# A change to a kernel

A Trainium2 kernel in Tile. Each change is traced through the code before it is run; then its result is given, and at the end why.

## The inputs

From the reference program:

~~~python
D_MODEL = 2048
BATCH = 1
SEQ = 512
DEPTH = 1
GRID_W = 64
CTX_LEN = 256
SSM_WIDTH = D_MODEL // 2
SSM_GROUP = 16
SSM_GROUPS = SSM_WIDTH // SSM_GROUP
SSM_STATE = 64
FFT_WIDTH = D_MODEL - SSM_WIDTH
FFT_GROUPS = 4
FFT_GROUP = FFT_WIDTH // FFT_GROUPS
N_BRANCH = 2
IN_WIDTH = SSM_WIDTH + FFT_WIDTH + N_BRANCH * D_MODEL
D_FF = 4 * D_MODEL
ALPHA = (2 * DEPTH) ** 0.25
BETA = (8 * DEPTH) ** -0.25
LN_EPS = 1e-5
DT_MIN = 1e-3
DT_MAX = 1e-1
POS_BASE = 10000.0
kernel_name = "hybrid_s5_fnet_dit_trunk"
_first_inputs = setup_inputs
_narrow_inputs = setup_inputs
~~~

The reference program's inputs, by name, type and shape:

~~~text
x: float32 [1, 512, 2048]
c: float32 [1, 2048]
ctx: float32 [1, 256, 2048]
c_ctx: float32 [2048]
w_mod: float32 [1, 2048, 12288]
b_mod: float32 [1, 12288]
w_in: float32 [1, 2048, 6144]
lam_re: float32 [1, 2, 64, 64]
lam_im: float32 [1, 2, 64, 64]
log_step: float32 [1, 2, 64]
ssm_b_re: float32 [1, 2, 64, 64, 16]
ssm_b_im: float32 [1, 2, 64, 64, 16]
ssm_c_re: float32 [1, 2, 64, 16, 64]
ssm_c_im: float32 [1, 2, 64, 16, 64]
d_skip: float32 [1, 1024]
w_glu: float32 [1, 1024, 1024]
w_ps: float32 [1, 1024, 2048]
w_pf: float32 [1, 1024, 2048]
w_o: float32 [1, 2048, 2048]
ln1_g: float32 [1, 2048]
ln1_b: float32 [1, 2048]
w_up: float32 [1, 2048, 8192]
w_down: float32 [1, 8192, 2048]
ln2_g: float32 [1, 2048]
ln2_b: float32 [1, 2048]
~~~

## The kernel

This version passes the check below. Parts that the changes do not touch are left out, as marked.

~~~python
import math
import numpy as np
import concourse.bass as bass
import concourse.tile as tile
from concourse import mybir
F32 = mybir.dt.float32
F32R = mybir.dt.float32r
I32 = mybir.dt.int32
AF = mybir.ActivationFunctionType
OP = mybir.AluOpType
D = 2048
T = 512
TC = 256
KT = D // 128
ALPHA = 2.0 ** 0.25
EPS = 1e-5
SL = 8
NJ, NJC = T // SL, TC // SL
NP = NJ + NJC
NDIR = (4, 2, 2, 2, 2, 2, 2, 2)
NF = 5 * NJ
def _consts():
# ... lines 23 to 50 left out
def layout(x, c, ctx, c_ctx, w_mod, b_mod, w_in, lam_re, lam_im, log_step, ssm_b_re, ssm_b_im,
           ssm_c_re, ssm_c_im, d_skip, w_glu, w_ps, w_pf, w_o, ln1_g, ln1_b, w_up, w_down, ln2_g, ln2_b):
    A = lambda v: np.asarray(v)
    C = np.ascontiguousarray
# ... lines 55 to 69 left out
    def narrow(w):
        n = w.shape[1] // 128
        return C(w.reshape(8, 128, n, 128).transpose(2, 1, 0, 3).reshape(n // 2, 2, 128, 1024)
                 .transpose(0, 2, 1, 3)).reshape(n // 2, 128, 2048)
# ... lines 74 to 84 left out
    def par(v):
        s = v.reshape(2, 16, 4, 64).transpose(3, 1, 0, 2).reshape(64, 128)
        p = v.reshape(2, 16, 2, 2, 64).transpose(3, 4, 1, 0, 2).reshape(128, 64)
        return C(np.concatenate([np.concatenate([s, s], 0), p], 1))
    o["lamr"], o["lami"] = par(lr), par(li)
    o["lstp"] = par(np.repeat(ls[:, :, None], 64, 2))
    def bc(a, b):
        v = np.concatenate([a, b], 0)
        return C(v.reshape(128, 2, 16, 4, 16).transpose(2, 0, 1, 3, 4)).reshape(16, 128, 128)
# ... lines 94 to 101 left out
class Stream:
    def __init__(self, nc, raw, hi, lo, nraw, ahead):
        self.nc, self.raw, self.hi, self.lo = nc, raw, hi, lo
        self.nraw, self.ahead = nraw, ahead
        self.units, self.jobs = [], []
        self.loaded, self.njob, self.nload = {}, 0, 0
        self.ready, self.low = [], [nc.vector]
        self.pins = set()
    def add(self, ap, cuts=None):
        u = len(self.units)
        self.units.append(ap)
        if cuts is None:
            w = ap.shape[1] // 2
            cuts = ((0, w), (w, w))
        for c, w in cuts:
            self.jobs.append((u, c, w))
    def plain(self, ap, f, hold=False):
        self.jobs.append((len(self.units), f, hold))
        self.units.append(ap)
    def load(self):
        u = self.nload
        self.nload += 1
        if u in self.loaded:
            return
        ap = self.units[u]
        t = self.raw.tile([128, 2048], F32, name="raw", tag="raw")
        w = ap.shape[-1] * (ap.shape[1] if len(ap.shape) == 3 else 1)
        d = t[:, :w]
        self.nc.sync.dma_start(d if len(ap.shape) == 2 else d.rearrange("p (a b) -> p a b", a=ap.shape[1]), ap)
        self.loaded[u] = t
    def fill(self, n=None):
        cur = self.jobs[self.njob][0] if self.njob < len(self.jobs) else len(self.units)
        while self.nload < min([len(self.units)] + [u + (n or self.nraw) for u in {cur} | self.pins]):
            self.load()
    def step(self):
# ... lines 137 to 141 left out
        else:
            r = self.loaded[u][:, c:c + w]
            h = self.hi.tile([128, 1024], F32R, name="whi", tag="whi")
            l = self.lo.tile([128, 1024], F32R, name="wlo", tag="wlo")
# ... lines 146 to 150 left out
    def pump(self):
        self.fill()
        if self.jobs[self.njob][0] in self.loaded and self.njob < len(self.jobs) and callable(self.jobs[self.njob][1]):
            self.step()
    def prepare(self):
        while self.njob < len(self.jobs) and len(self.ready) < 1 + self.ahead:
            c, hold = self.jobs[self.njob][1:]
            if callable(c) and hold:
                break
            self.step()
    def take(self):
        self.prepare()
        return self.ready.pop(0)
class Slots:
    def __init__(self):
        self.now, self.pe, self.post, self.gens = 0, {}, {}, []
    def later(self, k, f, pe=False):
        (self.pe if pe else self.post).setdefault(self.now + k, []).append(f)
    def gen(self, g, rate):
        f = [g, rate, 0.0]
        self.gens.append(f)
        return f
# ... lines 173 to 191 left out
    def flush(self, *gens):
        while any(g in self.gens for g in gens) or (not gens and (self.pe or self.post or self.gens)):
            self.run()
        if gens:
            self.settle()
    def settle(self):
        while self.pe or self.post:
            self.run()
def trunk(tc, I, out, dbg=None):
    nc = tc.nc
    V, S, G, P, Q = nc.vector, nc.scalar, nc.gpsimd, nc.tensor, nc.sync
    pools = []
    def pool(name, bufs=1, side="left", **k):
        p = tc.tile_pool(name=name, bufs=bufs, side=side, **k)
        h = p.__enter__()
        pools.append(p)
        return h, p
    def close(p):
        pools.remove(p)
        p.__exit__(None, None, None)
    ms = tc.manual_schedule()
    ms.__enter__()
    def show(name, ap):
        if dbg is not None and name in dbg:
            Q.dma_start(dbg[name], ap)
# ... lines 217 to 222 left out
    def mmps(name="mm"):
        return psum.tile([128, 512], F32, name=name, tag="mm", bufs=6)
    def axps(name="ax"):
        return psum.tile([128, 512], F32, name=name, tag="ax", bufs=2)
    def small(pl, w, name, bufs=2, dt=F32):
        return pl.tile([128, w], dt, name=name, tag=name, bufs=bufs)
    def const_in(name, shape):
        t = const.tile(shape, F32, name="c_" + name)
        Q.dma_start(t, I[name])
        return t
# ... lines 233 to 250 left out
    def bstats(z):
        st = const.tile([128, 4, 6], F32, name="bst", tag="bst", bufs=2)
        for k in range(4):
            V.bn_stats(st[:, k], z[:, k * 512:(k + 1) * 512])
        return st
    def moments(*stats):
        n = len(stats)
        mv = const.tile([128, 2, 2], F32, name="bmv", tag="bmv", bufs=2)
        for i, s_ in enumerate(stats):
            V.bn_aggr(mv[:, i], s_.rearrange("p a b -> p (a b)"))
        r = rsqrt(mv[:, :n, 1], n)
        nb = small(const, 2, "bnb")[:, :n]
        V.scalar_tensor_tensor(nb, mv[:, :n, 0], 0.125, r, op0=OP.mult, op1=OP.mult)
        V.tensor_scalar(r, r, -0.125, None, op0=OP.mult)
        m = [(r[:, i:i + 1], nb[:, i:i + 1]) for i in range(n)]
        return m if n > 1 else m[0]
    def mm3(ps, a, b, start, stop):
        (ah, al), (bh, bl) = a, b
        P.matmul(ps, ah, bh, start=start, stop=False)
        P.matmul(ps, ah, bl, start=False, stop=False)
        P.matmul(ps, al, bh, start=False, stop=stop)
    def transposes(src, alloc=axps):
        ps = alloc()
        for k in range(4):
            P.transpose(ps[:, k * 128:(k + 1) * 128], src[:, k * 128:(k + 1) * 128], ident)
        return ps
# ... lines 277 to 288 left out
    uT = uf.tile([128, 8, T], F32, name="uT")
    f1 = uf.tile([128, 2, 2, 256], F32, name="f1")
    st, st_p = pool("start")
    xn2 = st.tile([128, 8, T], F32, name="xn2")
    xnT = lambda k: uT[:, k] if k < 8 else xn2[:, k - 8]
    X = big.tile([128, 8, D], F32, name="X", tag="HM")
# ... lines 295 to 307 left out
    one01 = const.tile([128, 3], F32, name="one01")
# ... lines 309 to 311 left out
    modT = const.tile([128, 96], F32, name="modT")
    modC = const.tile([128, 32], F32, name="modC")
    mt = {}
    def mload(i):
        if i < 32:
            mt[i] = st.tile([128, 2048], F32, name="mraw", tag="mraw", bufs=3)
            Q.dma_start(mt[i], I["wmodh"][i // 4, i % 4])
    W = Stream(nc, rawp, hip, lop, 3, 2)
# ... lines 320 to 323 left out
    cc = const.tile([128, KT, 2], F32, name="cc")
    for i, src in enumerate((cT, ccT)):
        S.activation(cc[:, :, i], src, AF.Sigmoid)
        V.tensor_tensor(cc[:, :, i], cc[:, :, i], src, OP.mult)
# ... lines 328 to 330 left out
    def mstep(acc, w, col, first):
        if first:
            V.tensor_scalar(acc, w, col, None, op0=OP.mult)
        else:
            V.scalar_tensor_tensor(acc, w, col, acc, op0=OP.mult, op1=OP.add)
    class Mod:
        def __init__(self, q):
            self.q, self.ps, self.nd, self.accs = q, None, NDIR[q], []
        def add(self, lhs, rhs, last):
            first = self.ps is None
            if first:
                self.ps = axps("cols")
            P.matmul(self.ps[:2], lhs, rhs, start=first, stop=last)
        def unit(self, r):
# ... lines 345 to 348 left out
            for k in range(4):
# ... lines 350 to 354 left out
                if kt == 0:
                    self.accs = [st.tile([128, 512], F32, name=n, tag=n, bufs=2) for n in ("macl", "macc")]
# ... lines 357 to 359 left out
        def finish(self):
            for i, a in enumerate(self.accs):
                self.add(one01[:, i:i + 2], a, i == 1)
            self.row = st.tile([2, 512], F32, name="mrow", tag="mrow", bufs=1)
            S.activation(self.row, self.ps[:2], AF.Copy)
        def cols(self):
            ps = axps("mcol")
            for j in range(4):
                P.transpose(ps[:, 2 * j:2 * j + 2], self.row[:, j * 128:(j + 1) * 128], ident[:2, :2])
            pv = ps[:, :8].rearrange("p (s k v) -> p s k v", s=2, v=2)
            for i, dst in enumerate((modT, modC)):
                for s_ in range(2):
                    o = 16 * s_ + 2 * self.q
                    V.tensor_tensor(dst[:, o:o + 2], pv[:, s_, :, i], bmodT[:, o:o + 2], OP.add)
    def features(q):
        hs = []
        for k in (2 * q, 2 * q + 1):
            h = st.tile([128, T], F32, name="hr", tag="hr", bufs=2)
            S.activation(h, xnT(k), AF.Identity, scale=modT[:, 16 + k:17 + k], bias=modT[:, k:k + 1])
            S.activation(HM[:, 0, k], h, AF.Copy)
            hs.append(h)
        for k, h in zip((2 * q, 2 * q + 1), hs):
            V.tensor_tensor(HM[:, 1, k], h, HM[:, 0, k], OP.subtract)
    def part(q, i):
        wh, wl = W.take()
        for t in range(3):
            for kk in range(2):
                k = 2 * q + kk
                c = (2 * t + kk) * 128
                mm3(keep[3 * i + t], (wh[:, c:c + 128], wl[:, c:c + 128]), (HM[:, 0, k], HM[:, 1, k]), k == 0, k == KT - 1)
    md = Mod(0)
    pos = {}
    def xpos(tt):
        for c in range(2):
            pos[tt, c] = ps = mmps()
            P.matmul(ps, psel[:64, tt * 128:(tt + 1) * 128], ptab[:64, c * 512:(c + 1) * 512], start=True, stop=True)
# ... lines 396 to 409 left out
    def xturn(tt, both):
        for k4 in range(4):
            ps = transposes(xts[tt][:, k4 * 512:(k4 + 1) * 512], mmps)
            dst = (uT if k4 < 2 else xn2)[:, 4 * (k4 % 2):4 * (k4 % 2) + 4, tt * 128:(tt + 1) * 128]
            if both and k4 % 2:
                V.tensor_copy(dst, ps.rearrange("p (a b) -> p a b", a=4))
            else:
                S.activation(dst, ps.rearrange("p (a b) -> p a b", a=4), AF.Copy)
# ... lines 418 to 433 left out
    HM = big.tile([128, 2, KT, T], F32R, name="h", tag="HM")
# ... lines 435 to 462 left out
    sl = Slots()
    later = sl.later
    macc = {}
    def mod_units():
        for c in range(2, 6):
            for s_ in range(4):
                for r in range(4):
                    yield I["wmod"][c - 2, s_, r], lambda raw, u, c=c, s_=s_, r=r: mod_unit(raw, c, s_, r)
    def mod_unit(raw, c, s_, r):
        if r == 0:
            macc[0] = const.tile([128, 512], F32, name="macc", tag="macc", bufs=2)
# ... lines 474 to 478 left out
        def row():
            ps = axps()
            P.transpose(ps[:16, :128], modT[:, 16 * c:16 * c + 16], ident)
            def post():
                t = const.tile([16, 128], F32, name="mrow")
                S.activation(t, ps[:16, :128], AF.Copy)
                Q.dma_start(dM[c // 4], t)
            later(0, post)
        def pe():
            ps = axps()
            for j in range(4):
                P.matmul(ps[:, j:j + 1], acc[:, j * 128:(j + 1) * 128], ones, start=True, stop=True)
            later(0, lambda: V.tensor_tensor(modT[:, o:o + 4], ps[:, :4], bmodT[:, o:o + 4], OP.add))
            if c in (2, 5) and s_ == 3:
                later(2, row, pe=True)
        if r == 3:
            later(3, pe, pe=True)
    mu = mod_units()
    def queue(units, nmod=0):
        done = 0
        for i, (ap, cuts) in enumerate(units):
            W.add(ap, cuts)
            while done < (i + 1) * nmod // len(units):
                W.plain(*next(mu))
                done += 1
    whole = lambda n, us: [(I[n][u], None) for u in us]
    def product(nh, rhs, kts, n=T):
        ps = mmps()
        per = kts // nh
        for h in range(nh):
            wh, wl = W.take()
            def body():
                for k in range(per):
                    kt = h * per + k
                    mm3(ps[:, :n], (wh[:, k * 128:(k + 1) * 128], wl[:, k * 128:(k + 1) * 128]), rhs(kt),
                        kt == 0, kt == kts - 1)
            sl.run(body)
        return ps
    hrhs = lambda k: (HM[:, 0, k], HM[:, 1, k])
    ff, ff_p = pool("fft", side="left")
    CTt = ff.tile([128, 4, NF], F32, name="ctt")
    STt = ff.tile([128, 4, NF], F32, name="stt")
    Q.dma_start(CTt, I["ct"].rearrange("p (a b) -> p a b", a=4))
    Q.dma_start(STt, I["st"].rearrange("p (a b) -> p a b", a=4))
    NQ = ff.tile([128, 4, 128], F32, name="NQ")
    G.memset(NQ, 0.0)
    MIR = slice(255, 63, -1)
    NM = T - NF
    queue(whole("wi", range(2)), 2)
    for m in range(2):
        ps = product(2, hrhs, KT)
        later(0, lambda ps=ps, m=m: S.activation(uT[:, 6 + m], ps, AF.Copy))
    sl.settle()
    def context(tt):
        def f(raw, u):
            W.pins.add(u)
            r, nb = moments(bstats(raw))
            S.activation(raw, raw, AF.Identity, scale=r, bias=nb)
            def pe(k4):
                ps = transposes(raw[:, k4 * 512:(k4 + 1) * 512])
                if k4 == 3:
                    W.pins.remove(u)
                later(0, lambda: S.activation(xcT[:, 4 * k4:4 * k4 + 4, tt * 128:(tt + 1) * 128],
                                              ps.rearrange("p (a b) -> p a b", a=4), AF.Copy))
            for k4 in range(4):
                later(2 + k4 // 2, lambda k4=k4: pe(k4), pe=True)
        return f
    def cfeatures():
        for k in range(KT):
            t = cw.tile([128, TC], F32, name="hcr", tag="hcr", bufs=2)
            V.tensor_scalar(t, xcT[:, k], modC[:, 16 + k:17 + k], modC[:, k:k + 1], op0=OP.mult, op1=OP.add)
            S.activation(hc[:, 0, k], t, AF.Copy)
            V.tensor_tensor(hc[:, 1, k], t, hc[:, 0, k], OP.subtract)
            if k % 2:
                yield
# ... lines 554 to 565 left out
    def step1(g):
        XY = ff.tile([128, 4, 2, 128], F32, name="XY", tag="XY", bufs=2)
# ... lines 568 to 580 left out
    def step2(g, XY):
# ... lines 582 to 585 left out
        def evac():
            At = ff.tile([128, NF], F32, name="At", tag="At", bufs=1)
            S.activation(At, pa[:, :NF], AF.Copy)
            for i, (op, po) in enumerate(((OP.subtract, OP.add), (OP.add, OP.subtract))):
                r = ff.tile([128, T], F32, name="fr", tag="fr", bufs=2)
                V.tensor_tensor(r[:, NM:], At, pb[:, :NF], op)
                V.tensor_tensor(r[:, :NM], At[:, MIR], pb[:, MIR], po)
                Q.dma_start(pfs[2 * g + i], r)
        evac()
    box = {}
    def piece(g):
        nxt = step1(g + 1) if g < 3 else None
        step2(g, box.pop(g))
        box[g + 1] = nxt
    def last():
        pn = mmps()
        for tt in range(4):
            P.matmul(pn[:, :NF], NQ[:, tt], CTt[:, tt], start=tt == 0, stop=tt == 3)
        nqr = ff.tile([128, T], F32, name="nqr", tag="fr", bufs=2)
        S.activation(nqr[:, NM:], pn[:, :NF], AF.Copy)
        S.activation(nqr[:, :NM], pn[:, MIR], AF.Copy)
        for g in range(4):
            Q.dma_start(pfs[2 * g + 1, 32 * g:32 * g + 1], nqr[32 * g:32 * g + 1])
# ... lines 609 to 618 left out
    xcT = cx.tile([128, KT, TC], F32, name="xcT")
    hc = cx.tile([128, 2, KT, TC], F32R, name="hc")
    prmp, prm_p = pool("prm", side="right")
    prm = {n: prmp.tile([128, w], F32, name="f_" + n) for n, w in
# ... lines 623 to 625 left out
    def fexp(x, n):
        w = x.shape[1]
        mk = lambda nm, dt=F32: pp_.tile([128, w], dt, name=nm, tag=nm, bufs=1)
        k, r, p, i = mk("e_k"), mk("e_r"), mk("e_p"), mk("e_i", I32)
        o = pp_.tile([128, w], F32, name=n, tag=n, bufs=1)
        V.tensor_scalar(o, x, -110.0, 95.0, op0=OP.max, op1=OP.min)
        V.tensor_scalar(k, o, 1.0 / math.log(2.0), 12582912.0, op0=OP.mult, op1=OP.add)
        V.tensor_scalar(k, k, -12582912.0, None, op0=OP.add)
# ... lines 634 to 648 left out
    def cmul(eng, ore, oim, ar, ai, br, bi, t):
        eng.tensor_tensor(ore, ar, br, OP.mult)
        eng.tensor_tensor(t, ai, bi, OP.mult)
        eng.tensor_tensor(ore, ore, t, OP.subtract)
        eng.tensor_tensor(oim, ar, bi, OP.mult)
        eng.tensor_tensor(t, ai, br, OP.mult)
        eng.tensor_tensor(oim, oim, t, OP.add)
    def params():
        mk = lambda nm, w=192, tag=None: pp_.tile([128, w], F32, name=nm, tag=tag or nm, bufs=1)
# ... lines 658 to 660 left out
        pwt = pp_.tile([128, 16, 2, 72], F32, name="pwt")
# ... lines 662 to 673 left out
        for cc in (-6.28125, -1.93500518798828125e-3, -3.019915981956753e-7):
            V.scalar_tensor_tensor(an, k, cc, an, op0=OP.mult, op1=OP.add)
        V.tensor_scalar(an, an, 3.1415925, -3.1415925, op0=OP.min, op1=OP.max)
        S.activation(si, an, AF.Sin)
        S.activation(k, an, AF.Abs)
# ... lines 679 to 707 left out
        tp = pp_.tile([128, 16, 8, 4], F32, name="pw_t")
# ... lines 709 to 736 left out
    for m in range(8):
        ps = product(2, hrhs, KT)
        def evac(ps=ps, m=m):
            u = cw.tile([128, T], F32, name="usl", tag="usl", bufs=2)
            S.activation(u, ps, AF.Copy)
            S.dma_start(dUl[m], u)
        later(0, evac)
        if m == 4:
            fcf = sl.gen(cfeatures(), 1.5)
    sl.flush(fcf)
    W.low = [G]
    for m in range(8):
        ps = product(2, lambda k: (hc[:, 0, k], hc[:, 1, k]), KT, TC)
        def evac(ps=ps, m=m):
            u = cw.tile([128, T], F32, name="usl", tag="usl", bufs=2)
            S.activation(u[:, :TC], ps[:, :TC], AF.Copy)
            S.dma_start(dUc[m], u[:, :TC])
        later(0, evac)
    W.low = [V]
    sl.flush(fpar)
# ... lines 757 to 760 left out
    dsk = ss.tile([16, 64], F32, name="dsk")
    i16 = ss.tile([16, 16], F32, name="i16")
    Q.dma_start(dsk, I["dsk"])
    Q.dma_start(i16, I["i16"])
    def stages(gb, base):
        b, hh = divmod(gb, 2)
        g0 = 4 * gb
        o = {}
        at_ = lambda k, f, pe=False: later(max(base + k + 1, 0), f, pe)
        def load():
            o["bcs"] = ss.tile([128, 4, 2, 4, 16], F32, name="bcs", tag="bcs", bufs=1)
            Q.dma_start(o["bcs"].rearrange("p a b c d -> p (a b c d)"), I["bc"][gb])
            pk = ss.tile([128, 2, 72], F32, name="pkb", tag="pkb", bufs=3)
            Q.dma_start(pk, dPw[:, gb])
            for i, n in enumerate(("pr", "pi")):
                o[n] = pk[:, i].rearrange("p (d g n) -> p d g n", d=2, n=9)
            for n, t in prm.items():
                w = t.shape[1] // 16
                o[n] = t[:, w * gb:w * (gb + 1)].rearrange("p (d x) -> p d x", d=2)
        def loadu():
            U = o["U"] = ss.tile([128, 4, NP], F32, name="Ut", tag="Ut", bufs=3)
            for dst, src, n in ((U[:, :, :NJ], dUl, NJ), (U[:, :, NJ:], dUc, NJC)):
                Q.dma_start(dst, bass.AP(tensor=src.tensor, offset=src.offset + (b * 128 + 64 * hh) * SL * n,
                                         ap=[[n, 128], [16 * SL * n, 4], [1, n]]))
        def fbt():
            B1, B2, C1, C2 = (o["bcs"][:, i] for i in range(4))
            bt = o["bt"] = ss.tile([128, 2, 2, 4, 16], F32, name="bt", tag="bt", bufs=3)
            x1 = o["x1"] = ss.tile([128, 2, 2, 4, 16], F32, name="x1", tag="x1", bufs=2)
            t = ss.tile([128, 2, 4, 16], F32, name="btt", tag="btt", bufs=1)
            par = lambda n: o[n][:, :, :, None].to_broadcast([128, 2, 4, 16])
            V.tensor_tensor(bt[:, 0], par("cr"), B1, OP.mult)
            V.tensor_tensor(t, par("cis"), B2, OP.mult)
            V.tensor_tensor(bt[:, 0], bt[:, 0], t, OP.add)
            V.tensor_tensor(bt[:, 1], par("ncr"), B2, OP.mult)
            V.tensor_tensor(t, par("nci"), B1, OP.mult)
            V.tensor_tensor(bt[:, 1], bt[:, 1], t, OP.add)
            S.activation(x1[:, 0], C1, AF.Copy, scale=sgn)
            S.activation(x1[:, 1], C2, AF.Copy)
        def wop(e, dst, n, i, d):
            a = o[n][:, d]
            a = a[:, :, 0:SL] if d == 0 else a[:, :, 1:SL + 1]
            e.tensor_tensor(dst.rearrange("p g (c s) -> p g c s", s=SL),
                            a[:, :, None, :].to_broadcast([128, 4, 16, SL]),
                            o["bt"][:, i, d][:, :, :, None].to_broadcast([128, 4, 16, SL]), OP.mult)
        def vop(e, dst, n, i, d):
            e.tensor_tensor(dst.rearrange("p g (n c) -> p g n c", c=16),
                            o[n][:, d][:, :, :, None].to_broadcast([128, 4, 9, 16]),
                            o["x1"][:, i, d][:, :, None, :].to_broadcast([128, 4, 9, 16]), OP.mult)
        def wpool():
            o["wa"] = [ss.tile([128, 4, 128], F32, name="wa", tag="wa", bufs=3) for _ in range(2)]
            for d in range(2):
                wop(G, o["wa"][d], "pr", 0, d)
        def wdve(d):
            t = ss.tile([128, 4, 144], F32, name="tb", tag="tb", bufs=1)
            wop(V, t[:, :, :128], "pi", 1, d)
            V.tensor_tensor(o["wa"][d], o["wa"][d], t[:, :, :128], OP.add)
        def wtr(d):
            ps = axps()
            for g in range(4):
                P.transpose(ps[:, g * 128:(g + 1) * 128], o["wa"][d][:, g], ident)
            if d == 0:
                o["Wt"] = ss.tile([128, 2, 4, 128], F32, name="Wt", tag="Wt", bufs=1)
            later(0, lambda: S.activation(o["Wt"][:, d], ps.rearrange("p (a b) -> p a b", a=4), AF.Copy))
        def vpool():
            o["Vt"] = ss.tile([128, 2, 4, 144], F32, name="Vt", tag="Vt", bufs=3)
            for d in range(2):
                vop(G, o["Vt"][:, d], "pr", 0, d)
        def vdve(d):
            t = ss.tile([128, 4, 144], F32, name="tbv", tag="tb", bufs=1)
            vop(V, t, "pi", 1, d)
            V.tensor_tensor(o["Vt"][:, d], o["Vt"][:, d], t, OP.subtract)
        def pmat(h):
            if h == 0:
                o["Ps"] = ss.tile([16, 4, 240], F32, name="Ps", tag="Ps", bufs=1)
                o["ds"] = ss.tile([16, 4, 16], F32, name="ds", tag="ds", bufs=1)
            Ps, ds = o["Ps"], o["ds"]
            ps = axps()
            for i in range(2):
                g = 2 * h + i
                P.matmul(ps[:16, i * 256:i * 256 + 128], o["bt"][:, 0, 0, g], o["Vt"][:, 0, g, 0:128], start=True, stop=True)
                P.matmul(ps[:16, i * 256 + 128:i * 256 + 256], o["bt"][:, 0, 1, g], o["Vt"][:, 1, g, 16:144], start=True, stop=True)
            pv = ps[:16].rearrange("p (g d n) -> p g d n", g=2, d=2)
            def post():
                gs = slice(2 * h, 2 * h + 2)
                S.activation(Ps[:, gs, 112:240], pv[:, :, 0], AF.Copy)
                S.activation(Ps[:, gs, 0:112], pv[:, :, 1, 0:112], AF.Copy)
                V.tensor_tensor(ds[:, gs], i16[:, None, :].to_broadcast([16, 2, 16]),
                                dsk[:, g0 + 2 * h:g0 + 2 * h + 2, None].to_broadcast([16, 2, 16]), OP.mult)
                V.tensor_tensor(ds[:, gs], ds[:, gs], pv[:, :, 1, 112:128], OP.add)
                V.tensor_tensor(Ps[:, gs, 112:128], Ps[:, gs, 112:128], ds[:, gs], OP.add)
            later(0, post)
        def pstore():
            S.dma_start(dP[gb], o["Ps"].rearrange("p a b -> p (a b)"))
        def tload():
            o["Tt"] = ss.tile([128, 4, 128], F32, name="Tt", tag="Tt", bufs=1)
            for g in range(4):
                Q.dma_start(o["Tt"][:, g], bass.AP(tensor=dP.tensor, offset=dP.offset + gb * 16 * 960 + g * 240,
                                                   ap=[[960, 16], [16, SL], [1, 128]]))
        def etab(part):
            dg = lambda t: t.rearrange("p (d g) n -> p d g n", d=2)
            if part == 0:
                o["Er"] = ss.tile([128, 4, NP], F32, name="Er", tag="Er", bufs=2)
                o["Ei"] = ss.tile([128, 4, NP], F32, name="Ei", tag="Ei", bufs=2)
                G.memset(o["Er"][:, :, 0:1], 1.0)
                G.memset(o["Ei"][:, :, 0:1], 0.0)
                G.tensor_copy(dg(o["Er"])[:, :, :, 1], o["c8"])
                G.tensor_copy(dg(o["Ei"])[:, :, :, 1], o["s8"])
            Er, Ei = o["Er"], o["Ei"]
            Et = ss.tile([128, 4, 32], F32, name="Et", tag="Et", bufs=1)
            for n in ((2, 4, 8, 16), (32,), (64,))[part]:
                h = n // 2
                cmul(G, Er[:, :, n:n + 1], Ei[:, :, n:n + 1], Er[:, :, h:h + 1], Ei[:, :, h:h + 1],
                     Er[:, :, h:h + 1], Ei[:, :, h:h + 1], Et[:, :, 0:1])
                w = min(n, NP - n) - 1
                br, bi = (e[:, :, n:n + 1].to_broadcast([128, 4, w]) for e in (Er, Ei))
                cmul(G, Er[:, :, n + 1:n + 1 + w], Ei[:, :, n + 1:n + 1 + w], Er[:, :, 1:1 + w], Ei[:, :, 1:1 + w],
                     br, bi, Et[:, :, :w])
        def drive(d):
            ps = axps()
            for g in range(4):
                P.matmul(ps[:, g * NP:(g + 1) * NP], o["Wt"][:, d, g], o["U"][:, g], start=True, stop=True)
            pv = ps[:, :4 * NP].rearrange("p (a b n) -> p a b n", a=2, b=2)
            if d == 0:
                o["re"] = ss.tile([128, 2, 2, NP], F32, name="re", tag="re", bufs=2)
                o["im"] = ss.tile([128, 2, 2, NP], F32, name="im", tag="im", bufs=2)
            def post():
                for i, n in ((0, "re"), (1, "im")):
                    for par in range(2):
                        src = pv[64 * i:64 * i + 64, :, par]
                        dst = o[n][64 * par:64 * par + 64, d]
                        if d == 0:
                            S.activation(dst[:, :, NJC:], src[:, :, :NJ], AF.Copy)
                            S.activation(dst[:, :, :NJC], src[:, :, NJ:], AF.Copy)
                        else:
                            S.activation(dst, src[:, :, ::-1], AF.Copy)
            later(0, post)
        fl = lambda t: t.rearrange("p d g n -> p (d g) n")
        def rot(i):
            re, im = fl(o["re"]), fl(o["im"])
            n = ("vr", "vi")[i]
            v = o[n] = ss.tile([128, 4, NP], F32, name=n, tag=n, bufs=1)
            t = ss.tile([128, 4, NP], F32, name="vt", tag="vt", bufs=1)
            x, y, op = ((re, im, OP.add), (im, re, OP.subtract))[i]
            V.tensor_tensor(v, x, o["Er"], OP.mult)
            V.tensor_tensor(t, y, o["Ei"], OP.mult)
            V.tensor_tensor(v, v, t, op)
        def scan():
            for n, v in (("re", "vr"), ("im", "vi")):
                h = fl(o[n])
                for k in range(4):
                    V.tensor_tensor_scan(h[:, k], o["r8"][:, k // 2, k % 2:k % 2 + 1].to_broadcast([128, NP]),
                                         o[v][:, k], 0.0, OP.mult, OP.add)
        def back(i):
            s_ = slice(NJC - 1, NP - 1)
            hr, hi = fl(o["re"]), fl(o["im"])
            if i == 0:
                o["Hs"] = ss.tile([128, 2, 4, NJ], F32, name="Hs", tag="Hs", bufs=1)
            pa, pb, op = ((hr, hi, OP.subtract), (hi, hr, OP.add))[i]
            v = ss.tile([128, 4, NP], F32, name="bv", tag=("vr", "vi")[i], bufs=1)
            t = ss.tile([128, 4, NP], F32, name="bt_", tag="vt", bufs=1)
            V.tensor_tensor(v[:, :, :NJ], pa[:, :, s_], o["Er"][:, :, s_], OP.mult)
            V.tensor_tensor(t[:, :, :NJ], pb[:, :, s_], o["Ei"][:, :, s_], OP.mult)
            for par in range(2):
                p_ = slice(64 * par, 64 * par + 64)
                for d in range(2):
                    o_ = o["Hs"][64 * i:64 * i + 64, d].rearrange("p (a b) n -> p a b n", b=2)[:, :, par]
                    if d == 1:
                        o_ = o_[:, :, ::-1]
                    V.tensor_tensor(o_, v[p_, 2 * d:2 * d + 2, :NJ], t[p_, 2 * d:2 * d + 2, :NJ], op)
        def readout():
            ps = axps()
            for g in range(4):
                y = ps[:, g * NJ:(g + 1) * NJ]
                P.matmul(y, o["Tt"][:, g], o["U"][:, g, :NJ], start=True, stop=False)
                P.matmul(y, o["Vt"][:, 0, g, 16:144], o["Hs"][:, 0, g], start=False, stop=False)
                P.matmul(y, o["Vt"][:, 1, g, 0:128], o["Hs"][:, 1, g], start=False, stop=True)
            def post():
                Y = ss.tile([128, 4 * NJ], F32, name="Y", tag="Y", bufs=1)
                S.activation(Y, ps[:, :4 * NJ], AF.Copy)
                S.dma_start(bass.AP(tensor=dY.tensor, offset=dY.offset + gb * 4 * 8192, ap=[[NJ, 128], [8192, 4], [1, NJ]]),
                            Y.rearrange("p (g j) -> p g j", g=4))
            later(0, post)
        def yload():
            o["yT"] = ss.tile([128, SL, NJ], F32, name="yT", tag="yT", bufs=1)
            for g in range(8):
                Q.dma_start(o["yT"][16 * g:16 * g + 16],
                            bass.AP(tensor=dY.tensor, offset=dY.offset + (8 * b + g) * 8192,
                                    ap=[[NJ, 16], [16 * NJ, SL], [1, NJ]]))
        def gelu(i):
            y = o["yT"][:, ::-1]
            if i == 0:
                o["yv"] = ss.tile([128, SL, NJ], F32, name="yv", tag="yv", bufs=1)
            v = o["yv"]
            if i == 0:
                S.activation(v, y, AF.Square)
                S.activation(v, v, AF.Copy, scale=0.044715, bias=1.0)
            elif i == 1:
                V.tensor_tensor(v, v, y, OP.mult)
            elif i == 2:
                S.activation(v, v, AF.Tanh, scale=math.sqrt(2.0 / math.pi))
            elif i == 3:
                V.scalar_tensor_tensor(v, v, 1.0, y, op0=OP.add, op1=OP.mult)
            elif i == 4:
                S.activation(v, v, AF.Copy, scale=0.5)
                S.dma_start(dG[b], v.rearrange("p a b -> p (a b)"))
        for k, f, *a in ((-3, load), (0, fbt), (1, wpool), (2, vpool), (2, wdve, 0), (3, wdve, 1),
                         (3, etab, 0), (4, etab, 1), (5, etab, 2), (4, vdve, 0), (5, vdve, 1), (4, loadu),
                         (8, rot, 0), (9, rot, 1), (9, scan), (9, pstore), (10, tload), (10, back, 0), (11, back, 1)):
            at_(k, lambda f=f, a=a: f(*a))
        for k, f, *a in ((4, wtr, 0), (5, wtr, 1), (6, drive, 0), (7, drive, 1), (7, pmat, 0), (8, pmat, 1),
                         (13, readout)):
            at_(k, lambda f=f, a=a: f(*a), pe=True)
        if hh == 1:
            at_(14, yload)
            for i, k in enumerate((16, 17, 17, 18, 18)):
                at_(k, lambda i=i: gelu(i))
    for gb in range(16):
        stages(gb, 4 * gb)
    for m in range(32):
        ps = product(2, hrhs, KT)
        def evac(ps=ps, m=m):
            t = sp.tile([128, 512], F32, name="sg", tag="sp", bufs=2)
            S.activation(t, ps, AF.Sigmoid)
            S.dma_start(sgs[m], t)
        later(0, evac)
    def fparts(i):
        def f(raw, u):
            for k in range(4 * i, 4 * i + 4):
                r = raw[:, (k % 4) * 512:(k % 4 + 1) * 512]
                S.activation(HM[:, 0, k], r, AF.Copy)
                V.tensor_tensor(HM[:, 1, k], r, HM[:, 0, k], OP.subtract)
        return f
    for i in range(2):
        W.plain(pfs[4 * i:4 * i + 4].rearrange("k p t -> p k t"), fparts(i), hold=True)
    queue(whole("wpf", range(1, 7)) + [(I["wpf"][7][:, :1024], ((0, 1024),))])
    queue(whole("wglu", range(4)), 4)
    queue([(I["wpf"][7][:, 1024:], ((0, 1024),))])
    queue(whole("wps", range(8)), 8)
    queue(whole("wo", range(16)), 4)
    queue(whole("wo", range(16)))
    for _ in range(2):
        W.pump()
    def gparts(b):
        t = sp.tile([128, 512], F32, name="gtl", tag="sp", bufs=2)
        Q.dma_start(t, dG[b])
        def split():
            S.activation(HM[:, 0, 8 + b], t, AF.Copy)
            V.tensor_tensor(HM[:, 1, 8 + b], t, HM[:, 0, 8 + b], OP.subtract)
        return split
    for b in range(6):
        later(2 * b, lambda b=b: later(2, gparts(b)))
    def pf(m, pl):
        sf = pl.tile([128, 512], F32, name="sfl", tag="pfl", bufs=2)
        Q.dma_start(sf, sgs[m])
        ps = product(1, hrhs, 8)
        def evac():
            V.tensor_tensor(sf, sf, ps, OP.mult)
            later(0, lambda: S.dma_start(mfs[m], sf))
        later(0, evac)
    for m in range(15):
        pf(m, sp)
    sl.settle()
    for f in [gparts(b) for b in (6, 7)]:
        f()
    close(sp_p)
    close(prm_p)
    close(ss_p)
    W.ahead = 3
    gl, gl_p = pool("glu", side="left")
    ys = gl.tile([128, 2, 8, T], F32R, name="ys")
    sp, sp_p = pool("merge", side="right")
    for m in range(8):
        gt = sp.tile([128, 512], F32, name="gt", tag="gt", bufs=2)
        Q.dma_start(gt, dG[m])
        ps = product(1, lambda k: hrhs(8 + k), 8)
        def evac(ps=ps, m=m, gt=gt):
            t = sp.tile([128, 512], F32, name="gs", tag="sgt", bufs=3)
            S.activation(t, ps, AF.Sigmoid)
            V.tensor_tensor(t, t, gt, OP.mult)
            S.activation(ys[:, 0, m], t, AF.Copy)
            V.tensor_tensor(ys[:, 1, m], t, ys[:, 0, m], OP.subtract)
        evac()
    pf(15, sp)
    show("ys", raw32(ys[:, 0]))
    for m in range(16):
        sgt = sp.tile([128, 512], F32, name="sgt", tag="sgt", bufs=3)
        mft = sp.tile([128, 512], F32, name="mft", tag="mft", bufs=3)
        Q.dma_start(sgt, sgs[16 + m])
        Q.dma_start(mft, mfs[m])
        ps = product(1, lambda k: (ys[:, 0, k], ys[:, 1, k]), 8)
        def evac(ps=ps, m=m, sgt=sgt, mft=mft):
            V.tensor_tensor(sgt, sgt, ps, OP.mult)
            V.tensor_tensor(sgt, sgt, mft, OP.add)
            S.activation(HM[:, 0, m], sgt, AF.Copy)
            V.tensor_tensor(HM[:, 1, m], sgt, HM[:, 0, m], OP.subtract)
        if m < 15:
            later(0, evac)
        else:
            evac()
    sl.settle()
    close(sp_p)
    close(gl_p)
    show("mg", raw32(HM[:, 0]))
    zp, zp_p = pool("z", side="left")
    Z = zp.tile([128, 4, D], F32, name="Z")
    stt = zp.tile([128, 4, 4, 6], F32, name="stt")
    lnp, lnp_p = pool("ln", side="right")
    wo, wo_p = pool("wo", side="right")
    m2 = wo.tile([128, D], F32, name="m2")
    Q.dma_start(m2, dM[0:1].rearrange("o a b -> o (a b)").to_broadcast([128, D]))
    def wo_block(cb, tts):
        cs = slice(cb * 512, (cb + 1) * 512)
        pss = {tt: mmps() for tt in tts}
        xp = {}
        def fetch(tt):
            x = xp[tt] = wo.tile([128, 512], F32, name="xr", tag="xr", bufs=4)
            Q.dma_start(x, I["x"][tt * 128:(tt + 1) * 128, cs])
            t = wo.tile([128, 512], F32, name="pos", tag="pos", bufs=2)
            Q.dma_start(t, I["posr"][:, cs] if cb < 2 else
                        I["posc"][tt * 128:(tt + 1) * 128, cb * 512 - 1024:cb * 512 - 512])
            G.tensor_tensor(x, x, t, OP.add)
        for hf in range(8):
            wh, wl = W.take()
            if hf % 2 == 1 and hf // 2 < len(tts):
                fetch(tts[hf // 2])
            def body():
                for tt in tts:
                    ts = slice(tt * 128, (tt + 1) * 128)
                    for k in range(2):
                        kt = 2 * hf + k
                        mm3(pss[tt], (HM[:, 0, kt, ts], HM[:, 1, kt, ts]),
                            (wh[:, k * 512:(k + 1) * 512], wl[:, k * 512:(k + 1) * 512]), kt == 0, kt == KT - 1)
            sl.run(body)
        def evac(tt):
            V.tensor_tensor(Z[:, tt, cs], pss[tt], m2[:, cs], OP.mult)
            V.scalar_tensor_tensor(Z[:, tt, cs], xp[tt], ALPHA, Z[:, tt, cs], op0=OP.mult, op1=OP.add)
            V.bn_stats(stt[:, tt, cb], Z[:, tt, cs])
        for i, tt in enumerate(tts):
            later(i // 2, lambda tt=tt: evac(tt))
    def norms(tts):
        quad = lambda c: slice(c * 512, (c + 1) * 512)
        ms_ = moments(*[stt[:, tt] for tt in tts])
        st2 = [const.tile([128, 4, 6], F32, name="bst", tag="bst", bufs=2) for _ in tts]
        yield
        for tt, (r, nb) in zip(tts, ms_):
            for h in range(2):
                z = Z[:, tt, h * 1024:(h + 1) * 1024]
                S.activation(z, z, AF.Identity, scale=r, bias=nb)
            yield
        gb = {}
        def fetch(c):
            for n in ("g1", "b1"):
                gb[n, c] = lnp.tile([128, 512], F32, name="gb", tag="gb", bufs=4)
                Q.dma_start(gb[n, c], I[n][:, quad(c)].to_broadcast([128, 512]))
        fetch(0)
        for c in range(6):
            if c < 3:
                fetch(c + 1)
            for i, tt in enumerate(tts):
                if c < 4:
                    V.tensor_tensor(Z[:, tt, quad(c)], Z[:, tt, quad(c)], gb["g1", c], OP.mult)
                    G.tensor_tensor(Z[:, tt, quad(c)], Z[:, tt, quad(c)], gb["b1", c], OP.add)
                if c > 1:
                    V.bn_stats(st2[i][:, c - 2], Z[:, tt, quad(c - 2)])
                yield
        ms_ = moments(*st2)
        yield
        for tt, (r, nb) in zip(tts, ms_):
            ts = slice(tt * 128, (tt + 1) * 128)
            for k4 in range(4):
                n2 = const.tile([128, 512], F32, name="n2", tag="macc", bufs=2)
                S.activation(n2, Z[:, tt, quad(k4)], AF.Identity, scale=r, bias=nb)
                def pe(k4=k4, n2=n2, ts=ts):
                    ps = transposes(n2)
                    def post():
                        hr = lnp.tile([128, 4, 128], F32, name="hr2", tag="hr2", bufs=2)
                        for k in range(4):
                            kt = 4 * k4 + k
                            S.activation(hr[:, k], ps[:, k * 128:(k + 1) * 128], AF.Identity,
                                         scale=modT[:, 64 + kt:65 + kt], bias=modT[:, 48 + kt:49 + kt])
                        d = [HM[:, i, 4 * k4:4 * k4 + 4, ts] for i in range(2)]
                        S.activation(d[0], hr, AF.Copy)
                        V.tensor_tensor(d[1], hr, d[0], OP.subtract)
                    later(0, post)
                later(2, pe, pe=True)
                yield
            Q.dma_start(dX[tt], Z[:, tt])
    for b in range(8):
        queue(whole("wup", range(8 * b, 8 * b + 8)), 2 if 0 < b < 5 else 0)
        if b < 7:
            queue(whole("wdn", range(8 * b, 8 * b + 8)), 2 if 0 < b < 5 else 0)
            if b == 0:
                queue(whole("wup", range(8)))
                queue(whole("wdn", range(8)))
        else:
            queue(whole("wdn", range(56, 64)))
            queue([(I["wdn"][56 + u], None if u % 2 == 0 else ((0, 1024),)) for u in range(8)])
            ulast = len(W.units)
            queue([(I["wdn"][56 + u][:, 1024:], ((0, 1024),)) for u in range(1, 8, 2)])
    for cb in range(4):
        wo_block(cb, (0, 1))
    sl.settle()
    W.low = [V, G]
    fa = sl.gen(norms((0, 1)), 0.8)
    for cb in range(4):
        wo_block(cb, (2, 3))
    sl.flush(fa)
    close(wo_p)
    ml, ml_p = pool("mlp", side="left")
    at = {}
    def up(m, t0, t1):
        n = t1 - t0
        ps = product(2, lambda k: (HM[:, 0, k, t0:t1], HM[:, 1, k, t0:t1]), KT, n)
        def evac():
            if t0 == 0:
                at[m] = (ml.tile([128, T], F32R, name="ah", tag="ah", bufs=8),
                         ml.tile([128, T], F32R, name="al", tag="al", bufs=8))
            ah, al = at[m]
            r = ml.tile([128, T], F32, name="rl", tag="rl", bufs=2)
            S.activation(r[:, :n], ps[:, :n], AF.Relu)
            V.tensor_tensor(r[:, :n], r[:, :n], r[:, :n], OP.mult)
            S.activation(ah[:, t0:t1], r[:, :n], AF.Copy)
            V.tensor_tensor(al[:, t0:t1], r[:, :n], ah[:, t0:t1], OP.subtract)
        return evac
    def down(tts, hfs, pss):
        for hf in hfs:
            wh, wl = W.take()
            def body():
                for tt in tts:
                    ts = slice(tt * 128, (tt + 1) * 128)
                    for k in range(2):
                        kt = 2 * hf + k
                        mm3(pss[tt], (at[kt][0][:, ts], at[kt][1][:, ts]),
                            (wh[:, k * 512:(k + 1) * 512], wl[:, k * 512:(k + 1) * 512]),
                            hf == hfs[0] and k == 0, hf == hfs[-1] and k == 1)
            sl.run(body)
    def plus(ps, tt, cb, first):
        z = Z[:, tt, cb * 512:(cb + 1) * 512]
        if first:
            S.activation(z, ps, AF.Copy)
        else:
            V.tensor_tensor(z, z, ps, OP.add)
    fb = sl.gen(norms((2, 3)), 1)
    for tts in ((0, 1), (2, 3)):
        for m in range(8):
            ev = up(m, 128 * tts[0], 128 * tts[0] + 256)
            later(0, ev) if m < 7 else ev()
        for cb in range(4):
            pss = {tt: mmps() for tt in tts}
            down(tts, range(4), pss)
            for i, tt in enumerate(tts):
                later(i, lambda ps=pss[tt], tt=tt, cb=cb: plus(ps, tt, cb, True))
        if tts[0] == 0:
            sl.flush(fb)
            close(lnp_p)
            W.low = [V]
    m5p, m5p_p = pool("m5", side="right")
    m5 = m5p.tile([128, D], F32, name="m5")
    def residual():
        for cb in range(4):
            cs = slice(cb * 512, (cb + 1) * 512)
            for tt in range(4):
                x1 = m5p.tile([128, 512], F32, name="x1", tag="x1", bufs=1)
                Q.dma_start(x1, dX[tt, :, cs])
                yield
                V.tensor_tensor(Z[:, tt, cs], Z[:, tt, cs], m5[:, cs], OP.mult)
                V.scalar_tensor_tensor(Z[:, tt, cs], x1, ALPHA, Z[:, tt, cs], op0=OP.mult, op1=OP.add)
        yield
    fr = None
    for blk in range(1, 7):
        for m in range(8):
            ev = up(m, 0, T)
            later(0, ev) if m < 7 else ev()
        if blk == 6:
            Q.dma_start(m5, dM[1:2].rearrange("o a b -> o (a b)").to_broadcast([128, D]))
# ... lines 1236 to 1240 left out
    for m in range(8):
        ev = up(m, 0, T)
        later(0, ev) if m < 7 else ev()
        if m == 0:
            fr = sl.gen(residual(), 1.5)
    sl.flush(fr)
    F = big.tile([128, 8, D], F32, name="F", tag="HM")
# ... lines 1248 to 1254 left out
    def accum(ps, tt, cb, stats):
        cs = slice(cb * 512, (cb + 1) * 512)
        t = ml.tile([128, 512], F32, name="dt", tag="rl", bufs=2)
        V.tensor_tensor(t, ps, m5[:, cs], OP.mult)
        V.tensor_tensor(Z[:, tt, cs], Z[:, tt, cs], t, OP.add)
        if stats:
            V.bn_stats(stt[:, tt, cb], Z[:, tt, cs])
    def final(tt, w, engines):
        r, nb = moments(stt[:, tt])
        yield
        for c, e in zip(range(0, D, w), engines):
            z = Z[:, tt, c:c + w]
            S.activation(z, z, AF.Identity, scale=r, bias=nb)
            if w == 1024:
                yield
            e.tensor_tensor(z, z, F[:, 0, c:c + w], OP.mult)
            e.tensor_tensor(z, z, F[:, 1, c:c + w], OP.add)
            yield
            Q.dma_start(out[tt * 128:(tt + 1) * 128, c:c + w], z)
    for cb in range(4):
        pss = {tt: mmps() for tt in (0, 1)}
        down((0, 1), range(4), pss)
        for tt in (0, 1):
            later(tt, lambda ps=pss[tt], tt=tt, cb=cb: accum(ps, tt, cb, True))
    def finals():
        yield
        for tt in (0, 1):
            yield from final(tt, 1024, (V, G))
    W.low = [G, V]
    ff_ = sl.gen(finals(), 1)
    for cb in range(4):
        pss = {tt: mmps() for tt in (2, 3)}
        down((2, 3), range(3), pss)
        for tt in (2, 3):
            later(tt - 2, lambda ps=pss[tt], tt=tt, cb=cb: accum(ps, tt, cb, False))
    ws = [W.take() for _ in range(4)]
    sl.flush(ff_)
# ... lines 1292 to 1318 left out
def kernel(**inputs):
# ... lines 1320 to 1323 left out
    aps = {n[3:]: nc.dram_tensor(n, a.shape, mybir.dt.from_np(a.dtype), kind="ExternalInput").ap()
           for n, a in arrays.items()}
    out = nc.dram_tensor("out", (T, D), F32, kind="ExternalOutput").ap()
# ... lines 1327 to 1332 left out
~~~

## The check

Each version is built for the chip and then run in the instruction-level simulator with its race detector on. The run must end, and the outputs must be finite and agree with the reference within bounds. A version can fail by a data race, a semaphore race, a deadlock, NaN or inf, wrong values, a read of memory that it has not written, or a refusal by the build. The simulator fills memory that was never written with NaN and refuses most reads of bytes that still belong to an earlier tile. Tile gives a tile its slot at its first write; tiles of one tag take their slots in the order in which the code first writes them, while other ready work may be reordered; a deadlock over slots is found when the kernel is built.

## Change 1, to the kernel above

~~~diff
--- before.py
+++ after.py
@@ -972,7 +972,7 @@
             at_(k, lambda f=f, a=a: f(*a), pe=True)
         if hh == 1:
             at_(14, yload)
-            for i, k in enumerate((16, 17, 17, 18, 18)):
+            for i, k in enumerate((15, 16, 16, 17, 17)):
                 at_(k, lambda i=i: gelu(i))
     for gb in range(16):
         stages(gb, 4 * gb)
@@ -1007,8 +1007,8 @@
             S.activation(HM[:, 0, 8 + b], t, AF.Copy)
             V.tensor_tensor(HM[:, 1, 8 + b], t, HM[:, 0, 8 + b], OP.subtract)
         return split
-    for b in range(6):
-        later(2 * b, lambda b=b: later(2, gparts(b)))
+    for b in range(8):
+        later(2 * b, lambda b=b: later(2 - b // 7, gparts(b)))
     def pf(m, pl):
         sf = pl.tile([128, 512], F32, name="sfl", tag="pfl", bufs=2)
         Q.dma_start(sf, sgs[m])
@@ -1020,8 +1020,6 @@
     for m in range(15):
         pf(m, sp)
     sl.settle()
-    for f in [gparts(b) for b in (6, 7)]:
-        f()
     close(sp_p)
     close(prm_p)
     close(ss_p)
~~~

### Trace

1. The diff, hunk by hunk.
 - Hunk 1: for odd `gb`, the five `gelu` steps move from k = (16, 17, 17, 18, 18) to (15, 16, 16, 17, 17). Touched: `yT` and `yv` (one buffer each), and the store to `dG[b]`.
 - Hunk 2: the deferred `gparts` now covers b = 0..7 instead of 0..5. The split comes `2 - b // 7` slots after the load. Touched: tag `sp` (2 buffers), `HM[:, 0/1, 8 + b]`, reads of `dG[6]` and `dG[7]`.
 - Hunk 3: the immediate `gparts` of 6 and 7 after `sl.settle()` is removed.

2. Slot numbers. Let N be `sl.now` when `stages` is called. `at_` registers at N + base + k + 1. The 32 gate products each call `sl.run` twice, so `now` is N+64 when the `gparts` loop registers. The `queue` and `W.pump` calls between them run no slot in the printed lines. The 15 calls of `pf` run one body each, covering N+64 to N+78, and `settle` starts at N+79. The body of `run` is left out. Its lists are built by `setdefault(...).append`, and no printed line reorders them.

3. Does `gelu` now run before its input is loaded? First trip, gb = 1, base 4: readout at N+18 with its store to `dY` through `later(0, post)`, `yload` at N+19, `gelu(0)` at N+20, `gelu(1)` and `(2)` at N+21, `(3)` and `(4)` at N+22. Middle trip, gb = 7, base 28: `yload` N+43, `gelu` N+44, N+45, N+46. Last, gb = 15, base 60: readout N+74, `yload` N+75, `gelu(0)` N+76, then N+77, N+78. `S.activation(v, y, AF.Square)` is still issued after all eight loads of `yT`, and Tile's access tracking makes it wait for their completion. The two steps sharing a slot are registered in order of i, so `(1)` precedes `(2)` and `(3)` precedes `(4)`.

4. Do the single buffers `yT` and `yv` collide across trips? The next odd `gb` is 8 slots on. For base 4 the last read of `yT` is at N+22, and the next `yload` is at N+27. The next `yv` is written at N+28, after the store issued at N+22. Moving earlier only widens that gap.

5. Can a `gparts` load be issued before its `dG[b]` is stored? Inside the lambda, `gparts(b)` is evaluated at once, so its DMA is issued in slot N+64+2b.
 - b = 0: store at N+22, load at N+64.
 - b = 6, gb = 13, base 52: store at N+70, load at N+76.
 - b = 7: store at N+60+17+1 = N+78, load at N+64+14 = N+78, the same slot.
 For b = 7 the order within the list decides. `gelu(4)` was appended during the `stages` loop, before the gate products. The lambda was appended after them. So `S.dma_start(dG[b], ...)` precedes `Q.dma_start(t, dG[b])`.

6. The two DMAs sit on different queues, and the Trainium skill (DMA: Bandwidth & Descriptors) says that queue placement orders nothing and that a dependent DMA must wait on the first one's completion semaphore. Tile records the store and then the load of the same `dG[7]` bytes as a RAW dependency and emits that wait. Without the hunk 1 shift the store would fall at N+79, after the load; with it the order holds.

7. Tag `sp`, two buffers. Load 5 is at N+74 and split 5 at N+76. Load 6 is at N+76 and split 6 at N+78. Load 7 is at N+78, listed before split 6, which was appended only at N+76. At that moment tiles 6 and 7 are held, and tile 7 takes the buffer freed by split 5 at N+76. At the start, the evacuation of gate 31 is registered at N+64 ahead of the b = 0 lambda, so `sg` tiles come first in order. Each wait points at an instruction already issued, and `gelu(3)` and `(4)` need nothing behind the load on Q, so no cycle forms.

8. Is anything still reading `HM` 14 and 15? The gate products read k = 0..15, ending with the body at N+63. `pf` passes kts = 8 with `hrhs`, so it reads k = 0..7. The splits at N+78 and N+79 write 14 and 15, untouched in between, and any late gate read is an ordinary tracked WAR.

9. Does split 7 run at all before `close(sp_p)`? The lambda runs at N+78 in `pf(14)` and registers at N+78+1. `settle` loops `while self.pe or self.post`, so it is issued at N+79. The first merge product reads `hrhs(8 + k)` after that. All eight blocks have a writer: the removed block covered 6 and 7, now `range(8)` does.

10. Did `settle` change length, disturbing the weight stream? Formerly `gelu` ended at N+79; now split 7 does, as does the `pf(14)` evacuation. The slot count is unchanged, and the pool closes stay after it.

11. No fault was found. The riskiest new access is the load of `dG[7]` in the same slot as its store. It is closed by the append order and the tracked dependency. The forecast is a pass, with a small remainder for the left-out `run`.

Verdict before the run: it passes the check (chance of passing: 94 in 100).

### Result

The version passed the check.

## Why change 1 passed

A near version produced NaN or inf:

~~~text
NonfiniteError: d_g_85 has 65536 nan elements, 100%
~~~

From that version to this one:

~~~diff
--- before.py
+++ after.py
@@ -1009,5 +1009,5 @@
         return split
     for b in range(8):
-        later(min(2 * b, 13), lambda b=b: later(2, gparts(b)))
+        later(2 * b, lambda b=b: later(2 - b // 7, gparts(b)))
     def pf(m, pl):
         sf = pl.tile([128, 512], F32, name="sfl", tag="pfl", bufs=2)
~~~

The riskiest access is the load of `dG[7]`. For gb = 15, base is 60, so `gelu(4)` with `S.dma_start(dG[b], ...)` lands at N+60+17+1 = N+78. In the passing version `later(2 * b, ...)` puts the lambda for b = 7 at N+64+14 = N+78 too. `gelu(4)` was appended during the `stages` loop and the lambda after the gate products, so the store comes before the load in the list, and Tile makes the load wait on it as a tracked dependency.

The near version used `min(2 * b, 13)`, which issued that load at N+77, one slot before the store. The load then had no earlier write to depend on. Its message, `d_g_85 has 65536 nan elements, 100%`, fits one block of 128 x 512 = 65536 elements, likely `dG[7]`, still holding the simulator's NaN fill.

The rule, read from the code and the statement that unwritten memory holds NaN, is that Tile orders a read only behind writes already issued. The other change on that line, `2 - b // 7`, gives b = 7 a one-slot wait, so its split stays at N+79 although the load moved one slot later.

On a chip. No chip run of this version is shown, and a pass in the simulator leaves that open.

The trace in hindsight. The forecast was right. Step 5 decided it, with step 6 supplying the tracked wait between the two queues. The recounted slots agree: store N+78, load N+78, split N+79. Only the last sentence of step 4 is too broad: the gap widens for `yT` (N+23 to N+27 before, N+22 to N+27 now), but for `yv` the store and the next write both move one slot earlier, so that gap stays at six slots. The near run supports the claim that the load must not precede the store; the pass supports the same-slot order. Both rest on the left-out `run`, which steps 2, 5 and 7 take to advance one slot per call and to run a slot's list in append order. The pass also fits the slot count for tag `sp` in step 7, without measuring it.

To carry over. When a deferred load is moved earlier, compute the slot of the store that feeds it for the last trip, and if both fall in one slot, check which was appended first.
